# A change to a kernel

A Trainium2 kernel in raw Bass. Each change is traced through the code before it is run; then its result is given, and at the end why.

## The inputs

From the reference program:

~~~python
D_MODEL = 1024
BATCH = 1
SEQ = 1024
DEPTH = 1
D_MIX = D_MODEL
N_BRANCH = 3
LRU_HEADS = 4
LRU_BLOCK = D_MIX // LRU_HEADS
LRU_CONV_WIDTH = 4
LRU_C = 8.0
HGRN_HEADS = 8
HGRN_DK = D_MIX // HGRN_HEADS
HGRN_DV = D_MIX // HGRN_HEADS
HGRN_CHUNK = 64
GATE_CLIP = 30.0
CONF_WIDTH = 31
MEM_LEN = 256
XA_HEADS = 4
XA_HEAD_DIM = D_MODEL // XA_HEADS
D_FF = 4 * D_MODEL
EPS = 1e-6
IN_SPLIT_SIZES = (D_MIX, D_MIX,
                  D_MIX, D_MIX, D_MIX, D_MIX,
                  D_MIX, D_MIX,
                  N_BRANCH * D_MODEL)
N_IN = sum(IN_SPLIT_SIZES)
kernel_name = "hybrid_rglru_hgrn2_conformer_block"
~~~

The reference program's inputs, by name, type and shape:

~~~text
x: float32 [1, 1024, 1024]
mem: float32 [1, 256, 1024]
hgrn_lower_bounds: float32 [1, 1024]
norm_pre_mix: float32 [1, 1024]
norm_post_mix: float32 [1, 1024]
w_in: float32 [1, 1024, 11264]
lru_conv_w: float32 [1, 4, 1024]
lru_conv_b: float32 [1, 1024]
lru_wx: float32 [1, 4, 256, 256]
lru_bx: float32 [1, 1024]
lru_wa: float32 [1, 4, 256, 256]
lru_ba: float32 [1, 1024]
lru_lambda: float32 [1, 1024]
hgrn_norm_g: float32 [1, 128]
conf_dw_w: float32 [1, 31, 1024]
conf_dw_b: float32 [1, 1024]
conf_ln_g: float32 [1, 1024]
conf_ln_b: float32 [1, 1024]
w_branch: float32 [1, 3, 1024, 1024]
w_mix_out: float32 [1, 1024, 1024]
norm_pre_xa: float32 [1, 1024]
norm_post_xa: float32 [1, 1024]
mem_norm_g: float32 [1, 1024]
xa_wq: float32 [1, 1024, 1024]
xa_wkv: float32 [1, 1024, 2048]
xa_wo: float32 [1, 1024, 1024]
norm_pre_mlp: float32 [1, 1024]
norm_post_mlp: float32 [1, 1024]
mlp_w1: float32 [1, 1024, 4096]
mlp_w2: float32 [1, 4096, 1024]
~~~

## The kernel

This version passes the check below. Parts that the changes do not touch are left out, as marked.

~~~python
from contextlib import ExitStack
import concourse.bass as bass
from concourse import mybir
F32 = mybir.dt.float32
F32R = mybir.dt.float32r
U8 = mybir.dt.uint8
ACT = mybir.ActivationFunctionType
ALU = mybir.AluOpType
AX_X = mybir.AxisListType.X
P = 128
D = 1024
T = 1024
M = 256
KB = D // P
HALF = T // 2
CHUNK = 128
NCH = T // CHUNK
LEVELS = 7
CW, LW = 31, 4
# ... lines 20 to 29 left out
 LRU_BA, LRU_LAM, HG_G, CONF_B, CONF_G, CONF_LB) = range(16)
LRU_W = 16
# ... lines 32 to 36 left out
N_CONF = N_KV + 2 * KB
N_LRU = N_CONF + 2 * KB
N_HG = N_LRU + 2 * KB
N_GATE = N_HG + 4 * KB
N_BR = N_GATE + 3 * KB
N_MIX = N_BR + 2 * 3 * KB
N_Q = N_MIX + 2 * KB
N_WO = N_Q + 2 * KB
N_MLP = N_WO + 2 * KB
N_END = N_MLP + 2 * 2 * FFB * KB
W_BR = N_BR
W_MIX = W_BR + 3 * KB
W_Q = W_MIX + KB
# ... lines 50 to 55 stand in the diff
        self.eng, self.sem, self.base, self.k = eng, sem, 0, 0
    def at(self, ins):
        ins.then_inc(self.sem, 1)
        self.k += 1
        return self.base + self.k
    def wait(self, value):
        self.eng.wait_ge(self.sem, value)
    def loop(self, per, start=0):
        self.per, self.start, self.before = per, start, self.base + self.k
    def body(self, i):
        self.base, self.k = self.before + (i - self.start) * self.per, 0
    def end(self, n):
        assert self.k == self.per, (self.k, self.per)
        self.base, self.k = self.before + (n - self.start) * self.per, 0
def runs(eng, n, peel=1):
    yield from range(peel)
    with eng.Fori(peel, n) as i:
        yield i
def first(i):
    return type(i) is int and i == 0
def build(nc, xT, memT, wall, lru_gates, params, masks, ident_in, out):
    with ExitStack() as ctx:
        def sem(name):
            return ctx.enter_context(nc.semaphore(name))
        def sems(name, n=2):
            return [sem(f"{name}{i}") for i in range(n)]
        origin = -(-nc.sbuf_base // 64) * 64
        def at(name, offset, shape, dt=F32):
            return nc.alloc_sbuf_tensor_at(name, shape, dt, offset=origin + offset)
        ROW = T * 4
        HROW = HALF * 4
        ident = at("ident", 0, [P, P])
        ones = at("ones", 512, [P, P])
# ... lines 89 to 92 left out
        WGT = 1472 + 4 * KB * NP + 512 + 64
# ... lines 94 to 97 left out
        KV_SLOT = (0, 2, 1, 3)
        M0 = N_CONF // 2
        HT = WGT + 6 * ROW
# ... lines 101 to 103 left out
        CONV = HT + 16 * ROW
        PAD = CW - 1
        UB = (T + PAD + 2) * 4
        ub = [at(f"ub{p}", CONV + p * UB, [P, T + PAD]) for p in range(2)]
        sigb = at("sigb", CONV + 2 * UB, [P, T])
        cacc = [at(f"cacc{p}", CONV + 2 * UB + (1 + p) * ROW, [P, T]) for p in range(2)]
        cout = at("cout", CONV + 2 * UB + 3 * ROW, [P, T])
        gbuf = at("gbuf", CONV + 2 * UB + 4 * ROW, [P, T])
        cmu = at("cmu", CONV + 2 * UB + 5 * ROW, [P, T])
        crs = at("crs", CONV + 2 * UB + 6 * ROW, [P, T])
        ARENA = CONV + 2 * UB + 7 * ROW
# ... lines 115 to 121 stand in the diff
        mask_f = at("mask_f", ARENA + 19 * ROW, [P, LEVELS, CHUNK // 2])
        x_sb = at("x_sb", ARENA, [P, KB, T])
        mem = at("mem", ARENA + 8 * ROW, [P, KB, M])
# ... lines 125 to 153 left out
        hg = {}
        for i, name in enumerate(names):
# ... lines 156 to 168 stand in the diff
        rn = [at(f"rn{h}", ARENA + 19 * ROW + h * HROW, [P, HALF]) for h in range(2)]
        assert origin + ARENA + 20 * ROW <= nc.sbuf_usable_end, (origin + ARENA + 20 * ROW, nc.sbuf_usable_end)
        hx_hi = [at(f"hx_hi{h}", HT + h * 8 * ROW, [P, KB, HALF], F32R) for h in range(2)]
        hx_lo = [at(f"hx_lo{h}", HT + h * 8 * ROW + 4 * ROW, [P, KB, HALF], F32R) for h in range(2)]
# ... lines 173 to 175 left out
        pt_hi = at("pt_hi", HT + 10 * ROW, [P, MT, HALF], F32R)
        pt_lo = at("pt_lo", HT + 11 * ROW, [P, MT, HALF], F32R)
        ps = [ctx.enter_context(nc.psum_tensor(f"ps{u}", [P, T], F32)) for u in range(2)]
# ... lines 179 to 184 stand in the diff
        glu_d = dram("glu_d", [KB // 2, P, T])
        conv_d = dram("conv_d", [KB, P, T])
        lru_d = dram("lru_d", [KB, P, T])
        hgrn_d = dram("hgrn_d", [KB, P, T])
        gate_d = dram("gate_d", [3 * KB, P, T])
        x_d = dram("x_d", [D, T])
        branch_d = (lru_d, hgrn_d, conv_d)
        def half_pair(d, t, h):
            return d[bass.ds(t, 2), :, h * HALF:(h + 1) * HALF].rearrange("t p n -> p t n")
        def rows_pair(d, j, h):
            return d[2 * j * P:(2 * j + 2) * P, h * HALF:(h + 1) * HALF].rearrange("(t p) n -> p t n", p=P)
        def pc(c, j):
            return par[:, bass.ds(c, 1), j]
        eps = small[:, 15:16]
        def one(d, t):
            return d[bass.ds(t, 1)].rearrange("t p n -> p (t n)")
# ... lines 201 to 205 left out
        w_split = sem("w_split")
        w_high = sem("w_high")
        mm_done = sem("mm_done")
        evac = sems("evac")
        dve_step, act_step = sem("dve_step"), sem("act_step")
        exps_ready = sem("exps_ready")
        consts_ready = sem("consts_ready")
        mem_sq_done, mem_acc_done, mem_stat, mem_rt = sem("mem_sq_done"), sem("mem_acc_done"), sem("mem_stat"), sem("mem_rt")
        mem_scaled, mem_normed = sem("mem_scaled"), sem("mem_normed")
        kv_hi_done, kv_stored = sem("kv_hi_done"), sem("kv_stored")
        xsq_done, xacc_done, x_stat, x_rt = sem("xsq_done"), sem("xacc_done"), sem("x_stat"), sem("x_rt")
        h_normed, h_hi_done, h_split = sem("h_normed"), sem("h_hi_done"), sem("h_split")
        conv_done, conv_stored, glu_stored, glu_loaded = sem("conv_done"), sem("conv_stored"), sem("glu_stored"), sem("glu_loaded")
        lg_loaded, lg_split, xc_ready, xc_hi_done, lru_split = (sem(s) for s in ("lg_loaded", "lg_split", "xc_ready", "xc_hi_done", "lru_split"))
        lmm_done, lgate_done, la_ready, ldec_done, lm_ready, lmult_done, ylru_ready = (
            sem(s) for s in ("lmm_done", "lgate_done", "la_ready", "ldec_done", "lm_ready", "lmult_done", "ylru_ready"))
        ylru_stored = sem("ylru_stored")
        hsig, hsigq, hsigg, diag_done, lv_ready, lv_done, lv_free = (
            sem(s) for s in ("hsig", "hsigq", "hsigg", "diag_done", "lv_ready", "lv_done", "lv_free"))
        vtr_done, vtok_done, kr_ready, ktr_done, krt_done, ds_done, state_ready = (
            sem(s) for s in ("vtr_done", "vtok_done", "kr_ready", "ktr_done", "krt_done", "ds_done", "state_ready"))
        out_done, osq_done, oc_done, hstat_done, hrt_done, hy_ready, hy_stored, hy_free = (
            sem(s) for s in ("out_done", "osq_done", "oc_done", "hstat_done", "hrt_done", "hy_ready", "hy_stored", "hy_free"))
        gate_stored = sems("gate_stored")
        csum_ready, cmean_mm, cmean_ready, cdev_loaded, cdev_ready, cdev_sq, cvar_ready, cvar_mm, cstd_ready = (
            sem(s) for s in ("csum_ready", "cmean_mm", "cmean_ready", "cdev_loaded", "cdev_ready", "cdev_sq",
                             "cvar_ready", "cvar_mm", "cstd_ready"))
        y_loaded, y_pre, y_hi_done, y_split = (sem(s) for s in ("y_loaded", "y_pre", "y_hi_done", "y_split"))
        g_loaded, g_used, mg_ready, mg_hi_done, mg_split = (sem(s) for s in ("g_loaded", "g_used", "mg_ready", "mg_hi_done", "mg_split"))
        sq_done = sem("sq_done")
        nacc_ready, nstat_done, nrt_done = sems("nacc_ready"), sems("nstat_done"), sems("nrt_done")
        xs_loaded, x_new, xnsq_done, xn_used, x_stored = (sem(s) for s in ("xs_loaded", "x_new", "xnsq_done", "xn_used", "x_stored"))
        hn_ready, hn_hi_done, hx_split = sem("hn_ready"), sem("hn_hi_done"), sem("hx_split")
        q_hi_done, kv_loaded = sem("q_hi_done"), sem("kv_loaded")
        sc_done, nmax_ready, exp_done, p_ready, tr_done, pt_hi_done, pt_split, pv_done, o_hi_done, o_split = (
            sem(s) for s in ("sc_done", "nmax_ready", "exp_done", "p_ready", "tr_done", "pt_hi_done", "pt_split",
                             "pv_done", "o_hi_done", "o_split"))
        relu_done, ff_hi_done, ff_split, ysq_done = (sem(s) for s in ("relu_done", "ff_hi_done", "ff_split", "ysq_done"))
# ... lines 244 to 246 left out
        def _(pe):
# ... lines 248 to 251 left out
            def take(m, u):
                pe.wait_ge(w_split, 2 * (m - M0) + u + 1)
                pe.wait_ge(evac[u], m)
            def product(u, out, hi, lo, cols=slice(None)):
                for k in range(KB):
                    mm = mm3(out, w_hi[:, u, k], w_lo[:, u, k], hi[:, k, cols], lo[:, k, cols], k == 0, k == KB - 1)
                return mm
            def half_of(u, n):
                cols = slice(n * HALF, (n + 1) * HALF)
                return product(u, ps[u][:, cols], h_hi, h_lo, cols)
            def full_tile(m, u):
# ... lines 263 to 273 stand in the diff
                if n >= 2:
                    pe.wait_ge(evac[u], n // 2)
# ... lines 276 to 278 left out
            def values_tile(n):
                slot, group, pair = KV_SLOT[n % 4], (n - KB) // 4, n % 4
# ... lines 281 to 349 left out
                def product(c, ch):
                    mm = nc.tensor.matmul(xb[:, ch], hg["vtok"][:, ch], hg["attn"][:, ch], start=True, stop=c == 0)
                    if c:
                        before = slice((c - 1) * CHUNK, c * CHUNK)
                        mm = nc.tensor.matmul(xb[:, ch], hg["state"][:, before], hg["qpf"][:, ch], start=False, stop=True)
                    return mm
# ... lines 356 to 406 left out
            def all_tokens_sum(acc, ready, count, done):
                pe.wait_ge(ready, count)
                for n in range(2):
                    cols = slice(n * HALF, (n + 1) * HALF)
                    mm = nc.tensor.matmul(xa[:, cols], ones[:], acc[:, cols], start=True, stop=True)
                mm.then_inc(done, 1)
# ... lines 413 to 434 stand in the diff
            with_norm(N_MIX + KB, hx_hi[1], hx_lo[1], 0, 1)
            pe.wait_ge(hx_split, 4)
# ... lines 437 to 458 left out
            def values(h, hd):
                i = h * XA_HEADS + hd
# ... lines 461 to 466 stand in the diff
                        w = slice(t * P, (t + 1) * P)
                        mm = mm3(spare[dt], vh[:, mt, w], vl[:, mt, w], pt_hi[:, mt], pt_lo[:, mt], mt == 0, mt == MT - 1)
                    mm.then_inc(pv_done, 1)
            pe.wait_ge(kv_loaded, 64)
            for h in range(2):
# ... lines 472 to 474 left out
                for hd in range(XA_HEADS):
                    if hd + 1 < XA_HEADS:
                        scores(h, hd + 1)
# ... lines 478 to 485 stand in the diff
                pe.wait_ge(hx_split, 8 + 4 * (h + 1))
                for kind, b in MLP_ORDER:
                    if kind == "up":
# ... lines 489 to 497 stand in the diff
                        pe.wait_ge(ff_split, KB * (FFB * h + b + 1))
                        with_norm(n0, hx_hi[b % 2], hx_lo[b % 2])
# ... lines 500 to 502 left out
        def _(dve):
            v = nc.vector
            s = Steps(dve, dve_step)
            def done(ins):
                s.wait(s.at(ins))
            def low(out, full, hi):
                return v.tensor_tensor(out, full, hi.bitcast(F32), ALU.subtract)
            def scaled(out, x, gain, r):
                return v.scalar_tensor_tensor(out, x, gain, r, ALU.mult, ALU.mult)
            def newton(y, t, total, scale):
                done(v.scalar_tensor_tensor(t, total, EPS / scale, t, ALU.add, ALU.mult))
                return v.scalar_tensor_tensor(y, t, 1.5, y, ALU.subtract, ALU.mult)
            def add(out, a, b):
                return v.tensor_tensor(out, a, b, ALU.add)
            def mul(out, a, b):
                return v.tensor_tensor(out, a, b, ALU.mult)
            def sub(out, a, b):
                return v.tensor_tensor(out, a, b, ALU.subtract)
# ... lines 521 to 780 left out
                head(h)
            s.end(KB)
# ... lines 783 to 871 stand in the diff
                if j == 0:
                    ins = add(nacc[h][:], nt[:, 0], nt[:, 1])
                else:
                    done(add(nacc[h][:], nacc[h][:], nt[:, 0]))
                    ins = add(nacc[h][:], nacc[h][:], nt[:, 1])
# ... lines 877 to 910 left out
            def beside(c, q, pair):
                h = c % 2
                pair(0)
                recip(h, q)
                residual(c, (0, 1))
                pair(1)
                residual(c, (2, 3))
                pair(2)
                if c < 4:
                    recip(h, q + 1)
                    renorm(c, (0, 1))
                pair(3)
                if c < 4:
                    renorm(c, (2, 3))
            def queries_out(h, j):
# ... lines 926 to 932 stand in the diff
            beside(1, 1, lambda j: queries_out(0, j))
# ... lines 934 to 953 left out
            for h in range(2):
                softmax(h * XA_HEADS)
                for hd in range(XA_HEADS):
# ... lines 957 to 961 left out
                    for dt in range(2):
                        t = 2 * hd + dt
                        dve.wait_ge(o_hi_done, 2 * i + dt + 1)
                        low(yb_lo[h][:, t], spare[dt], yb_hi[h][:, t]).then_inc(o_split, 1)
            dve.wait_ge(x_stored, 16 * 8)
# ... lines 967 to 977 stand in the diff
                    dve.wait_ge(ff_hi_done, n + 1)
                    low(hx_lo[b % 2][:, t], sqm[:, u], hx_hi[b % 2][:, t]).then_inc(ff_split, 1)
# ... lines 980 to 1007 stand in the diff
                            else:
                                done(add(nacc[h][:], nacc[h][:], sqm[:, 0]))
                                ins = add(nacc[h][:], nacc[h][:], sqm[:, 1])
# ... lines 1011 to 1017 left out
        def _(act):
            a = nc.scalar
            s = Steps(act, act_step)
            def done(ins):
                s.wait(s.at(ins))
            def copy(out, x, scale=1.0):
                return a.activation(out, x, ACT.Copy, scale=scale)
            def rsqrt(y, t, x, scale):
                done(a.activation(y, x, ACT.Abs_reciprocal_sqrt, bias=eps, scale=scale))
                return a.activation(t, y, ACT.Square, scale=(scale / 2) ** 0.5)
# ... lines 1028 to 1130 left out
            with act.Fori(1, KB) as h:
                s.body(h)
# ... lines 1133 to 1151 stand in the diff
                        if r or not first(i):
                            act.wait_ge(gate_stored[u], 48 * i + 16 * r)
                        act.wait_ge(mm_done, 2 * m + u + 1)
# ... lines 1155 to 1194 stand in the diff
                h = c % 2
# ... lines 1196 to 1236 left out
                    normed_high(c, 3)
            def queries_high(h, j):
# ... lines 1239 to 1245 stand in the diff
            beside(1, 1, lambda j: queries_high(0, j))
            for j in range(4):
# ... lines 1248 to 1259 left out
            for h in range(2):
                exponentials(h * XA_HEADS)
                for hd in range(XA_HEADS):
# ... lines 1263 to 1269 left out
                    for dt in range(2):
                        act.wait_ge(pv_done, 2 * i + dt + 1)
                        copy(yb_hi[h][:, 2 * hd + dt], spare[dt]).then_inc(o_hi_done, 1)
# ... lines 1273 to 1289 stand in the diff
            for h in range(2):
# ... lines 1291 to 1306 stand in the diff
                                act.wait_ge(evac[u], m0 + j + 1)
                            a.activation(sqm[:], xx[h][:, 2 * j:2 * j + 2], ACT.Square).then_inc(ysq_done, 1)
# ... lines 1309 to 1324 left out
        def _(sp):
            def weights(m, u, shift=0):
                if type(m) is not int or m > M0:
                    sp.wait_ge(w_split, 2 * (m - M0) + u - 1)
                sp.dma_start(w_raw[:, u], wall[bass.ds(2 * m + u - shift, 1)].rearrange("o p n -> p (o n)")).then_inc(w_loaded[u], 16)
# ... lines 1330 to 1381 left out
            def hgrn_store(h):
                sp.wait_ge(hy_ready, h)
                sp.dma_start(one(hgrn_d, h - 1), hg["gg"][:]).then_inc(hy_stored, 16)
                sp.wait_ge(hy_stored, 16 * h)
# ... lines 1386 to 1394 left out
                    sp.sem_inc(hy_free, 1)
            def gate_store(m):
# ... lines 1397 to 1446 stand in the diff
                weight_tiles(n, n + KB, shift)
            sp.wait_ge(mm_done, N_Q + KB)
# ... lines 1449 to 1467 left out
    lx, ly, hq, hf, hi, hgate, ca, cg = (win[i] for i in range(8))
# ... lines 1469 to 1509 left out
~~~

## The check

Each version is built for the chip and then run in the instruction-level simulator with its race detector on. The run must end, and the outputs must be finite and agree with the reference within bounds. A version can fail by a data race, a semaphore race, a deadlock, NaN or inf, wrong values, a read of memory that it has not written, or a refusal by the build. The simulator fills memory that was never written with NaN and refuses most reads of bytes that still belong to an earlier tile.

## Change 1, to the kernel above

~~~diff
--- before.py
+++ after.py
@@ -50,6 +50,12 @@
 W_WO = W_Q + KB
 W_MLP = W_WO + KB
 W_END = W_MLP + 2 * FFB * KB
+BR_SPLITS = {q: (q + 4,) for q in range(20)}
+BR_SPLITS.update({4: (), 5: (8, 9), 6: (10,), 7: (11,)})
+def stage_loads(p):
+    return p + 1 if p < 8 else p + 1 - KB // 2
+def sums_to(q):
+    return 2 * sum((i // 4) % 3 > 0 for i in range(q + 1))
 MLP_ORDER = [("up", 0), ("up", 1), ("down", 0), ("up", 2), ("down", 1), ("up", 3), ("down", 2), ("down", 3)]
 class Steps:
     def __init__(self, eng, sem):
@@ -115,7 +121,8 @@
         kv_sb = [at(f"kv{i}", CONV + 2 * i * ROW, s, F32R) for i, s in
                  enumerate(([P, KB, M], [P, KB, M], [P, MT, D], [P, MT, D]))]
         macc = at("macc", CONV, [P, KB, HALF])
-        gst = at("gst", CONV + 4 * ROW, [P, 2, HALF])
+        gst = [at(f"gst{i}", (CONV + 4 * ROW, ARENA + 18 * ROW)[i], [P, 2, HALF]) for i in range(2)]
+        cdev = at("cdev", HT + 8 * ROW, [P, KB, T])
         assert 5 * ROW <= 2 * UB + 3 * ROW
         xx = [at(f"xx{h}", CONV + h * 4 * ROW, [P, KB, HALF]) for h in range(2)]
         sqm = at("sqm", ARENA - ROW, [P, 2, HALF])
@@ -156,13 +163,13 @@
             hg[name] = at(f"hg_{name}", ARENA + i * ROW, [P, T])
         hqp = [at(f"hg_qp{i}", ARENA + 7 * ROW + i * HROW, [P, HALF]) for i in range(2)]
         hg["qs"] = at("hg_qs", CONV, [P, T])
-        hg["nw"] = at("hg_nw", CONV + ROW, [P, T])
-        assert 2 * ROW <= 2 * UB
+        hg["nw"] = at("hg_nw", CONV + 2 * UB + 6 * ROW, [P, T])
+        assert ROW <= UB
         hg["oc"] = at("hg_oc", CONV + 2 * UB + ROW, [P, T])
         hg["rt"] = at("hg_rt", CONV + 2 * UB + 2 * ROW, [P, T])
         yb_hi = [at(f"yb_hi{s}", ARENA + s * 8 * ROW, [P, KB, HALF], F32R) for s in range(2)]
         yb_lo = [at(f"yb_lo{s}", ARENA + s * 8 * ROW + 4 * ROW, [P, KB, HALF], F32R) for s in range(2)]
-        yst = at("yst", ARENA + 16 * ROW, [P, 2, HALF])
+        yst = [at(f"yst{i}", ARENA + (16 + i) * ROW, [P, 2, HALF]) for i in range(2)]
         xs = at("xs", ARENA + 16 * ROW, [P, 2, HALF])
         nt = at("nt", ARENA + 17 * ROW, [P, 2, HALF])
         nacc = [at(f"nacc{h}", ARENA + 18 * ROW + h * HROW, [P, HALF]) for h in range(2)]
@@ -179,6 +186,9 @@
         xa = ctx.enter_context(nc.psum_tensor("xa", [P, T], F32))
         xb = ctx.enter_context(nc.psum_tensor("xb", [P, T], F32))
         spare = [ps[u][:, HALF:] for u in range(2)]
+        stat = [xa[:, h * HALF:(h + 1) * HALF] for h in range(2)]
+        def half_bank(u, r):
+            return ps[u][:, r * HALF:(r + 1) * HALF]
         def dram(name, shape, dt=F32):
             return nc.dram_tensor(name, shape, dt, kind="Internal").ap()
         kv_d = [dram(f"kv_d{i}", [P, 2 * T]) for i in range(4)]
@@ -263,11 +273,15 @@
                 take(m, u)
                 half_of(u, 0)
                 half_of(u, 1).then_inc(mm_done, 1)
-            def half_tiles(m0, m1, hi, lo):
-                with pe.Fori(m0, m1) as m:
-                    for u in range(2):
-                        take(m, u)
-                        product(u, ps[u][:, 0:HALF], hi, lo).then_inc(mm_done, 1)
+            def half_pair(m, r, hi, lo):
+                for u in range(2):
+                    pe.wait_ge(w_split, 2 * m + u + 1)
+                    pe.wait_ge(evac[u], max(m - 1, N_BR // 2) if type(m) is int else m - 1)
+                    product(u, half_bank(u, r), hi, lo).then_inc(mm_done, 1)
+            def half_tiles(m0, hi, lo):
+                with pe.Fori(m0 // 2, m0 // 2 + 2) as i:
+                    for r in range(2):
+                        half_pair(2 * i + r, r, hi, lo)
             def keys_tile(n):
                 slot, u = KV_SLOT[n % 4], n % 2
                 pe.wait_ge(kvw_loaded[slot], 16 * (n // 4 + 1))
@@ -413,22 +427,27 @@
             all_tokens_sum(cmu, csum_ready, KB, cmean_mm)
             for i in range(6):
                 pe.wait_ge(y_split, 4 * (i + 1))
-                half_tiles((N_BR + KB * i) // 2, (N_BR + KB * (i + 1)) // 2, yb_hi[i % 2], yb_lo[i % 2])
-                if i == 0:
-                    all_tokens_sum(crs, cvar_ready, KB, cvar_mm)
+                if i > 1:
+                    half_tiles((N_BR + KB * i) // 2, yb_hi[i % 2], yb_lo[i % 2])
+                    continue
+                for j in range(4):
+                    half_pair(N_BR // 2 + 4 * i + j, j % 2, yb_hi[i], yb_lo[i])
+                    if i and j == 0:
+                        all_tokens_sum(crs, cvar_ready, KB, cvar_mm)
             def norm_stat(h, q):
                 pe.wait_ge(nacc_ready[h], q)
-                nc.tensor.matmul(spare[h], ones[:], nacc[h][:], start=True, stop=True).then_inc(nstat_done[h], 1)
+                nc.tensor.matmul(stat[h], ones[:], nacc[h][:], start=True, stop=True).then_inc(nstat_done[h], 1)
             def with_norm(n0, hi, lo, h=None, q=None):
                 m = n0 // 2
                 if h is None:
-                    half_tiles(m, m + 4, hi, lo)
+                    half_tiles(m, hi, lo)
                     return
-                half_tiles(m, m + 1, hi, lo)
+                half_pair(m, 0, hi, lo)
                 norm_stat(h, q)
-                half_tiles(m + 1, m + 3, hi, lo)
+                half_pair(m + 1, 1, hi, lo)
+                half_pair(m + 2, 0, hi, lo)
                 norm_stat(h, q + 1)
-                half_tiles(m + 3, m + 4, hi, lo)
+                half_pair(m + 3, 1, hi, lo)
             pe.wait_ge(mg_split, 8)
             with_norm(N_MIX, hx_hi[0], hx_lo[0])
             pe.wait_ge(mg_split, 16)
@@ -461,6 +480,9 @@
                 pe.wait_ge(pt_split, i + 1)
                 if i:
                     pe.wait_ge(o_split, 2 * i)
+                else:
+                    for u in range(2):
+                        pe.wait_ge(evac[u], N_WO // 2)
                 for dt in range(2):
                     t = 2 * hd + dt
                     for mt in range(MT):
@@ -478,8 +500,10 @@
                     probs_turn(h, hd)
                     values(h, hd)
             pe.wait_ge(o_split, 8)
-            with_norm(N_WO, yb_hi[0], yb_lo[0])
+            half_pair(N_WO // 2, 0, yb_hi[0], yb_lo[0])
             pe.wait_ge(o_split, 16)
+            for j in range(1, 4):
+                half_pair(N_WO // 2 + j, j % 2, yb_hi[0], yb_lo[0])
             with_norm(N_WO + KB, yb_hi[1], yb_lo[1], 0, 3)
             for h in range(2):
                 n0 = N_MLP + h * 2 * FFB * KB
@@ -489,9 +513,10 @@
                         if b == 0 and h == 0:
                             with_norm(n0, yb_hi[h], yb_lo[h], 1, 3)
                         elif b == 0:
-                            half_tiles(n0 // 2, n0 // 2 + 1, yb_hi[h], yb_lo[h])
+                            half_pair(n0 // 2, 0, yb_hi[h], yb_lo[h])
                             norm_stat(0, 5)
-                            half_tiles(n0 // 2 + 1, n0 // 2 + 4, yb_hi[h], yb_lo[h])
+                            for j in range(1, 4):
+                                half_pair(n0 // 2 + j, j % 2, yb_hi[h], yb_lo[h])
                         else:
                             with_norm(n0, yb_hi[h], yb_lo[h])
                     else:
@@ -783,89 +808,87 @@
             scores_out(KB - 1, LEVELS)
             states(KB)
             normed_output(KB, gated_output(KB, N_GATE // 2))
-            def split_branch(idx, j):
-                q = 4 * idx + j
-                dve.wait_ge(y_loaded, 16 * q + 16)
-                t = bass.ds(2 * j, 2)
-                if idx % 3 == 2:
-                    cols = slice((idx // 3) * HALF, (idx // 3 + 1) * HALF)
-                    for u in range(2):
-                        done(sub(yst[:, u], cmu[:, cols], yst[:, u]))
-                        mul(yst[:, u], yst[:, u], crs[:, cols]).then_inc(y_pre, 1)
-                dve.wait_ge(y_hi_done, q + 1)
-                low(yb_lo[idx % 2][:, t], yst[:], yb_hi[idx % 2][:, t]).then_inc(y_split, 1)
+            def centred(p):
+                idx, j = divmod(p, 4)
+                cols = slice((idx // 3) * HALF, (idx // 3 + 1) * HALF)
+                dve.wait_ge(cdev_ready, KB)
+                for u in range(2):
+                    mul(yst[p % 2][:, u], cdev[:, 2 * j + u, cols], crs[:, cols]).then_inc(y_pre, 1)
+            def split_branch(p):
+                idx, j = divmod(p, 4)
+                dve.wait_ge(y_hi_done, p + 1)
+                low(yb_lo[idx % 2][:, 2 * j:2 * j + 2], yst[p % 2][:], yb_hi[idx % 2][:, 2 * j:2 * j + 2]).then_inc(y_split, 1)
             v.memset(ub[0][:, 0:PAD], 0.0)
             done(v.memset(crs[:], 0.0))
-            s.loop(CW)
-            with dve.Fori(0, KB // 2) as i:
-                s.body(i)
+            for i in range(KB // 2):
                 dve.wait_ge(glu_loaded, 16 * i + 16)
-                last = conv_taps(ub[0], 2 * i + 1, range(CW), s.base)
+                last = conv_taps(ub[1 - i % 2], 2 * i + 1, range(CW), s.base + s.k)
                 conv_end(i + KB // 2, True, last)
-                split_branch(0, i)
-            s.end(KB // 2)
-            dve.wait_ge(cmean_ready, 1)
-            for idx in range(6):
-                h, br = idx // 3, idx % 3
-                s.loop(2 if idx in (1, 4) else 0)
-                with dve.Fori(0, KB // 2) as j:
-                    s.body(j)
-                    if idx < 5:
-                        split_branch(idx + 1, j)
-                    if idx == 0:
-                        for u, buf in enumerate((cout, gbuf)):
-                            dve.wait_ge(cdev_loaded, 32 * j + 32)
-                            sub(buf[:], buf[:], cmu[:]).then_inc(cdev_ready, 1)
-                        for u, buf in enumerate((cout, gbuf)):
-                            dve.wait_ge(cdev_sq, 2 * j + u + 1)
-                            if u:
-                                dve.wait_ge(cvar_ready, 2 * j + 1)
-                            add(crs[:], crs[:], buf[:]).then_inc(cvar_ready, 1)
-                        dve.wait_ge(cvar_ready, 2 * j + 2)
-                    m = N_BR // 2 + 4 * idx + j
-                    q = 4 * idx + j
-                    dve.wait_ge(g_loaded, 16 * q + 16)
+                split_branch(i)
+            def mixed_low(q):
+                h, j = q // 12, q % 4
+                for u in range(2):
+                    t = 2 * j + u
+                    dve.wait_ge(mg_hi_done, KB * h + t + 1)
+                    low(hx_lo[h][:, t], macc[:, t], hx_hi[h][:, t]).then_inc(mg_split, 1)
+            for q in range(24):
+                idx, j = divmod(q, 4)
+                m = N_BR // 2 + q
+                slot = gst[q % 2]
+                for p in BR_SPLITS.get(q, ()):
+                    if (p // 4) % 3 == 2:
+                        centred(p)
+                    split_branch(p)
+                if idx == 0:
+                    if j == 0:
+                        dve.wait_ge(cmean_ready, 1)
+                    dve.wait_ge(cdev_loaded, 16 * j + 16)
                     for u in range(2):
-                        dve.wait_ge(mm_done, 2 * m + u + 1)
-                        mul(gst[:, u], ps[u][:, 0:HALF], gst[:, u]).then_inc(evac[u], 1)
-                    if idx:
-                        dve.wait_ge(g_used, 8 * idx)
+                        t = 2 * j + u
+                        sub(cdev[:, t], cmu[:], cdev[:, t]).then_inc(cdev_ready, 1)
+                dve.wait_ge(g_loaded, 16 * q + 16)
+                for u in range(2):
+                    dve.wait_ge(mm_done, 2 * m + u + 1)
+                    out_ = slot[:, u] if idx % 3 else macc[:, 2 * j + u]
+                    mul(out_, half_bank(u, q % 2), slot[:, u]).then_inc(evac[u], 1)
+                if idx % 3:
+                    if idx % 3 == 2:
+                        dve.wait_ge(g_used, sums_to(q - 4))
                     for u in range(2):
                         dve.wait_ge(evac[u], m + 1)
-                        t = bass.ds(2 * j + u, 1)
-                        if br == 0:
-                            ins = v.tensor_copy(macc[:, t], gst[:, u])
-                        else:
-                            ins = add(macc[:, t], macc[:, t], gst[:, u])
-                        ins.then_inc(g_used, 1)
-                    if br == 2:
-                        for u in range(2):
-                            t = bass.ds(2 * j + u, 1)
-                            dve.wait_ge(mg_hi_done, KB * h + 2 * j + u + 1)
-                            low(hx_lo[h][:, t], macc[:, t], hx_hi[h][:, t]).then_inc(mg_split, 1)
-                s.end(KB // 2)
+                        t = 2 * j + u
+                        add(macc[:, t], macc[:, t], slot[:, u]).then_inc(g_used, 1)
                 if idx == 0:
+                    for u, buf in enumerate((cout, gbuf)):
+                        dve.wait_ge(cdev_sq, 2 * j + u + 1)
+                        if j or u:
+                            dve.wait_ge(cvar_ready, 2 * j + u)
+                        add(crs[:], crs[:], buf[:]).then_inc(cvar_ready, 1)
+                if ((q - 1) // 4) % 3 == 2 and q:
+                    mixed_low(q - 1)
+                if q == 4:
                     dve.wait_ge(cstd_ready, 1)
                     done(newton(crs[:], cout[:], xa[:], 1.0 / D))
+            mixed_low(23)
             def sum_out(turn, h, j):
                 n = KB * turn + 2 * j
                 for u in range(2):
                     t = 2 * j + u
                     dve.wait_ge(sq_done, n + u + 1)
                     if t == KB - 1:
-                        v.tensor_copy(xx[h][:, t], ps[u][:, 0:HALF]).then_inc(evac[u], 1)
+                        v.tensor_copy(xx[h][:, t], half_bank(u, j % 2)).then_inc(evac[u], 1)
                     if t == 0:
                         ins = v.tensor_copy(nacc[h][:], sqm[:, u])
                     else:
                         ins = add(nacc[h][:], nacc[h][:], sqm[:, u])
                     if t < KB - 1:
                         done(ins)
-                        v.tensor_copy(xx[h][:, t], ps[u][:, 0:HALF]).then_inc(evac[u], 1)
+                        v.tensor_copy(xx[h][:, t], half_bank(u, j % 2)).then_inc(evac[u], 1)
                     else:
                         ins.then_inc(nacc_ready[h], 1)
             def recip(h, q):
                 dve.wait_ge(nrt_done[h], q)
-                done(newton(rn[h][:], nacc[h][:], spare[h], 1.0 / D))
+                done(newton(rn[h][:], nacc[h][:], stat[h], 1.0 / D))
             def new_squares(c, j):
                 h = c % 2
                 dve.wait_ge(xnsq_done, 4 * c + j + 1)
@@ -926,7 +949,7 @@
                 for u in range(2):
                     t = 2 * j + u
                     dve.wait_ge(q_hi_done, KB * h + t + 1)
-                    low(yb_lo[h][:, t], ps[u][:, 0:HALF], yb_hi[h][:, t]).then_inc(evac[u], 1)
+                    low(yb_lo[h][:, t], half_bank(u, j % 2), yb_hi[h][:, t]).then_inc(evac[u], 1)
             for j in range(4):
                 sum_out(0, 0, j)
             beside(0, 1, lambda j: sum_out(1, 1, j))
@@ -967,11 +990,11 @@
             for j in range(4):
                 sum_out(2, 0, j)
             beside(2, 3, lambda j: sum_out(3, 1, j))
-            def up_out(m, h, b, j):
+            def up_out(m, h, b, j, r):
                 for u in range(2):
                     n = KB * (FFB * h + b) + 2 * j + u
                     dve.wait_ge(relu_done, n + 1)
-                    mul(sqm[:, u], sqm[:, u], ps[u][:, 0:HALF]).then_inc(evac[u], 1)
+                    mul(sqm[:, u], sqm[:, u], half_bank(u, r)).then_inc(evac[u], 1)
                 for u in range(2):
                     n = KB * (FFB * h + b) + 2 * j + u
                     t = bass.ds(2 * j + u, 1)
@@ -980,28 +1003,30 @@
             def wait_sum(m):
                 for u in range(2):
                     dve.wait_ge(evac[u], m)
-            def down_out(m, h, j):
+            def down_out(m, h, j, r):
                 for u in range(2):
                     t = bass.ds(2 * j + u, 1)
                     dve.wait_ge(mm_done, 2 * m + u + 1)
-                    add(xx[h][:, t], xx[h][:, t], ps[u][:, 0:HALF]).then_inc(evac[u], 1)
+                    add(xx[h][:, t], xx[h][:, t], half_bank(u, r)).then_inc(evac[u], 1)
             for h in range(2):
                 m0 = (N_MLP + h * 2 * FFB * KB) // 2
                 for kind, b in MLP_ORDER:
                     if kind == "up" and b == 0:
                         c = 3 + h
-                        beside(c, (3, 5)[h], lambda j: up_out(m0 + j, h, b, j))
+                        beside(c, (3, 5)[h], lambda j: up_out(m0 + j, h, b, j, j % 2))
                     elif kind == "up":
-                        with dve.Fori(0, KB // 2) as j:
-                            up_out(m0 + j, h, b, j)
+                        with dve.Fori(0, KB // 4) as i:
+                            for r in range(2):
+                                up_out(m0 + 2 * i + r, h, b, 2 * i + r, r)
                     elif 0 < b < FFB - 1:
                         wait_sum(m0)
-                        with dve.Fori(0, KB // 2) as j:
-                            down_out(m0 + j, h, j)
+                        with dve.Fori(0, KB // 4) as i:
+                            for r in range(2):
+                                down_out(m0 + 2 * i + r, h, 2 * i + r, r)
                     elif b:
                         wait_sum(m0)
                         for j in range(KB // 2):
-                            down_out(m0 + j, h, j)
+                            down_out(m0 + j, h, j, j % 2)
                             dve.wait_ge(ysq_done, 4 * h + j + 1)
                             if j == 0:
                                 done(add(nacc[h][:], sqm[:, 0], sqm[:, 1]))
@@ -1133,19 +1158,19 @@
                 head(h)
             s.end(KB)
             state_keys(KB)
-            def branch_high(idx, j):
-                q, h = 4 * idx + j, idx // 3
+            def branch_high(p):
+                idx, j = divmod(p, 4)
+                y = yst[p % 2]
                 if idx % 3 == 2:
                     for u in range(2):
-                        act.wait_ge(y_pre, KB * h + 2 * j + u + 1)
+                        act.wait_ge(y_pre, KB * (idx // 3) + 2 * j + u + 1)
                         c = 2 * j + u
-                        ins = a.activation(yst[:, u], yst[:, u], ACT.Silu, bias=pc(c, CONF_LB), scale=pc(c, CONF_G))
-                        s.at(ins)
-                    s.wait(s.base + 2)
+                        last = s.at(a.activation(y[:, u], y[:, u], ACT.Silu, bias=pc(c, CONF_LB), scale=pc(c, CONF_G)))
+                    s.wait(last)
                 else:
-                    act.wait_ge(y_loaded, 16 * q + 16)
-                copy(yb_hi[idx % 2][:, bass.ds(2 * j, 2)], yst[:]).then_inc(y_hi_done, 1)
-            for i in runs(act, 4):
+                    act.wait_ge(y_loaded, 16 * stage_loads(p))
+                copy(yb_hi[idx % 2][:, 2 * j:2 * j + 2], y[:]).then_inc(y_hi_done, 1)
+            for i in range(4):
                 for r in range(3):
                     for u, buf in enumerate((sigb, gbuf)):
                         m = N_GATE // 2 + 3 * i + r
@@ -1155,40 +1180,47 @@
                         a.activation(buf[:], ps[u][:], ACT.Sigmoid).then_inc(evac[u], 1)
                         if first(i) and r == 0:
                             (output, output_norm)[u](KB)
-                branch_high(0, i)
+                    if r == 1:
+                        branch_high(i)
             act.wait_ge(cmean_mm, 1)
             copy(cmu[:], xa[:], 1.0 / D).then_inc(cmean_ready, 1)
-            for idx in range(6):
-                h = idx // 3
-                act.wait_ge(mm_done, N_BR + KB * idx)
-                s.loop(2 if idx in (1, 4) else 0)
-                with act.Fori(0, KB // 2) as j:
-                    s.body(j)
-                    if idx < 5:
-                        branch_high(idx + 1, j)
-                    if idx == 0:
-                        for u, buf in enumerate((cout, gbuf)):
-                            act.wait_ge(cdev_ready, 2 * j + u + 1)
-                            a.activation(buf[:], buf[:], ACT.Square).then_inc(cdev_sq, 1)
-                    if idx % 3 == 2:
-                        for u in range(2):
-                            t = bass.ds(2 * j + u, 1)
-                            act.wait_ge(g_used, KB * idx + 2 * j + u + 1)
-                            copy(hx_hi[h][:, t], macc[:, t]).then_inc(mg_hi_done, 1)
-                s.end(KB // 2)
+            def mixed_high(q):
+                h, j = q // 12, q % 4
+                for u in range(2):
+                    t = 2 * j + u
+                    act.wait_ge(g_used, sums_to(q - 1) + u + 1)
+                    copy(hx_hi[h][:, t], macc[:, t]).then_inc(mg_hi_done, 1)
+            for q in range(24):
+                idx, j = divmod(q, 4)
+                if idx and q % 4 == 0:
+                    act.wait_ge(mm_done, N_BR + KB * idx)
+                for p in BR_SPLITS.get(q, ()):
+                    branch_high(p)
                 if idx == 0:
+                    for u, buf in enumerate((cout, gbuf)):
+                        act.wait_ge(cdev_ready, 2 * j + u + 1)
+                        if j == 0:
+                            act.wait_ge((conv_stored, gate_stored[1])[u], (16 * KB, 16 * 3 * KB // 2)[u])
+                        else:
+                            act.wait_ge(cvar_ready, 2 * j - 1 + u)
+                        a.activation(buf[:], cdev[:, 2 * j + u], ACT.Square).then_inc(cdev_sq, 1)
+                if ((q - 1) // 4) % 3 == 2 and q:
+                    mixed_high(q - 1)
+                if q == 4:
                     act.wait_ge(cvar_mm, 1)
                     rsqrt(crs[:], cout[:], xa[:], 1.0 / D).then_inc(cstd_ready, 1)
+            mixed_high(23)
             def squares(turn, h, j):
                 m = (N_MIX, N_MIX + KB, N_WO, N_WO + KB)[turn] // 2 + j
                 if j == 0 and turn:
                     act.wait_ge(nacc_ready[1 - h], (0, 1, 1, 3)[turn])
                 for u in range(2):
                     act.wait_ge(mm_done, 2 * m + u + 1)
-                    a.activation(sqm[:, u], ps[u][:, 0:HALF], ACT.Square).then_inc(sq_done, 1)
+                    act.wait_ge(evac[u], m)
+                    a.activation(sqm[:, u], half_bank(u, j % 2), ACT.Square).then_inc(sq_done, 1)
             def norm_root(h, q):
                 act.wait_ge(nstat_done[h], q)
-                rsqrt(rn[h][:], nacc[h][:], spare[h], 1.0 / D).then_inc(nrt_done[h], 1)
+                rsqrt(rn[h][:], nacc[h][:], stat[h], 1.0 / D).then_inc(nrt_done[h], 1)
             def load_residual(c, j):
                 act.dma_start(xs[:], rows_pair(xT if c < 2 else x_d, j, c % 2)).then_inc(xs_loaded, 16)
             def new_x(c, j):
@@ -1239,7 +1271,7 @@
                 for u in range(2):
                     t = 2 * j + u
                     act.wait_ge(mm_done, N_Q + KB * h + t + 1)
-                    copy(yb_hi[h][:, t], ps[u][:, 0:HALF]).then_inc(q_hi_done, 1)
+                    copy(yb_hi[h][:, t], half_bank(u, j % 2)).then_inc(q_hi_done, 1)
             for j in range(4):
                 squares(0, 0, j)
             beside(0, 1, lambda j: squares(1, 1, j))
@@ -1273,17 +1305,17 @@
             for j in range(4):
                 squares(2, 0, j)
             beside(2, 3, lambda j: squares(3, 1, j))
-            def up_relu(m, h, b, j):
+            def up_relu(m, h, b, j, r):
                 for u in range(2):
                     n = KB * (FFB * h + b) + 2 * j + u
-                    if b == 0 and h == 0 and j == 0:
+                    if b == 0 and h == 0 and type(j) is int and j == 0:
                         act.wait_ge(nacc_ready[1], 3)
-                    elif b == 0 and j == 0:
+                    elif b == 0 and type(j) is int and j == 0:
                         act.wait_ge(nacc_ready[0], 5)
                     else:
                         act.wait_ge(ff_split, n - 1)
                     act.wait_ge(mm_done, 2 * m + u + 1)
-                    a.activation(sqm[:, u], ps[u][:, 0:HALF], ACT.Relu).then_inc(relu_done, 1)
+                    a.activation(sqm[:, u], half_bank(u, r), ACT.Relu).then_inc(relu_done, 1)
                 for u in range(2):
                     act.wait_ge(evac[u], m + 1)
                     copy(hx_hi[b % 2][:, bass.ds(2 * j + u, 1)], sqm[:, u]).then_inc(ff_hi_done, 1)
@@ -1291,16 +1323,19 @@
                 m0 = (N_MLP + h * 2 * FFB * KB) // 2
                 for kind, b in MLP_ORDER:
                     if kind == "up" and b == 0:
-                        beside(3 + h, (3, 5)[h], lambda j: up_relu(m0 + j, h, b, j))
+                        beside(3 + h, (3, 5)[h], lambda j: up_relu(m0 + j, h, b, j, j % 2))
                     elif kind == "up":
-                        with act.Fori(0, KB // 2) as j:
-                            up_relu(m0 + j, h, b, j)
+                        with act.Fori(0, KB // 4) as i:
+                            for r in range(2):
+                                up_relu(m0 + 2 * i + r, h, b, 2 * i + r, r)
                     elif b == 0:
                         act.wait_ge(x_stored, 16 * 16)
-                        with act.Fori(0, KB // 2) as j:
-                            for u in range(2):
-                                act.wait_ge(mm_done, 2 * (m0 + j) + u + 1)
-                                copy(xx[h][:, bass.ds(2 * j + u, 1)], ps[u][:, 0:HALF]).then_inc(evac[u], 1)
+                        with act.Fori(0, KB // 4) as i:
+                            for r in range(2):
+                                j = 2 * i + r
+                                for u in range(2):
+                                    act.wait_ge(mm_done, 2 * (m0 + j) + u + 1)
+                                    copy(xx[h][:, bass.ds(2 * j + u, 1)], half_bank(u, r)).then_inc(evac[u], 1)
                     elif b == FFB - 1:
                         for j in range(4):
                             for u in range(2):
@@ -1397,50 +1432,60 @@
                 for u, buf in enumerate((sigb, gbuf)):
                     sp.wait_ge(evac[u], m)
                     sp.dma_start(one(gate_d, 2 * m - 2 + u - N_GATE), buf[:]).then_inc(gate_stored[u], 16)
-            def load_branch(idx, j):
-                sp.dma_start(yst[:], half_pair(branch_d[idx % 3], 2 * j, idx // 3)).then_inc(y_loaded, 16)
+            def load_branch(p):
+                idx, j = divmod(p, 4)
+                if p >= 2:
+                    sp.wait_ge(y_split, p - 1)
+                sp.dma_start(yst[p % 2][:], half_pair(branch_d[idx % 3], 2 * j, idx // 3)).then_inc(y_loaded, 16)
             def odd_conv_store(i):
                 sp.wait_ge(conv_done, KB // 2 + i)
                 sp.dma_start(one(conv_d, 2 * i - 1), cout[:]).then_inc(conv_stored, 16)
-            for i in runs(sp, KB // 2):
-                for r in range(3):
-                    m = N_GATE // 2 + 3 * i + r
-                    for u in range(2):
-                        weights(m, u)
-                    if r or not first(i):
-                        gate_store(m)
-                    if r == (2 if first(i) else 0):
-                        if first(i):
-                            hgrn_store(KB)
-                        else:
-                            odd_conv_store(i)
-                            sp.wait_ge(y_split, i)
-                        sp.wait_ge(csum_ready, KB // 2 + i)
-                        sp.dma_start(ub[0][:, PAD:], one(glu_d, i)).then_inc(glu_loaded, 16)
-                        load_branch(0, i)
-            for idx in range(6):
-                h, br = idx // 3, idx % 3
-                for j in runs(sp, KB // 2, peel=1 if idx == 0 else 0):
-                    for u in range(2):
-                        weights(N_BR // 2 + 4 * idx + j, u, 24 * h)
-                    if idx == 0 and first(j):
-                        gate_store(N_BR // 2)
-                        odd_conv_store(KB // 2)
-                        sp.wait_ge(csum_ready, KB)
+            def load_glu(i):
+                sp.dma_start(ub[1 - i % 2][:, PAD:], one(glu_d, i)).then_inc(glu_loaded, 16)
+            sp.wait_ge(glu_stored, 16 * KB // 2)
+            load_glu(0)
+            sp.wait_ge(evac[1], N_GATE // 2 - 1)
+            load_glu(1)
+            for g in range(12):
+                m = N_GATE // 2 + g
+                for u in range(2):
+                    weights(m, u)
+                if g:
+                    gate_store(m)
+                if g == 2:
+                    hgrn_store(KB)
+                    load_branch(0)
+                    load_branch(1)
+                if g in (4, 7, 10):
+                    i = g // 3
+                    odd_conv_store(i)
+                    load_branch(i + 1)
+                    if i < 3:
+                        load_glu(i + 1)
+            for q in range(24):
+                idx, j = divmod(q, 4)
+                m = N_BR // 2 + q
+                for u in range(2):
+                    weights(m, u, 24 * (idx // 3))
+                if q == 0:
+                    gate_store(m)
+                elif q > 1:
+                    if (q - 2) // 4 % 3:
+                        sp.wait_ge(g_used, sums_to(q - 2))
+                    else:
                         for u in range(2):
-                            sp.wait_ge(gate_stored[u], 16 * 3 * KB // 2)
-                        sp.wait_ge(conv_stored, 16 * KB)
-                    else:
-                        sp.wait_ge(g_used, 2 * (4 * idx + j))
-                    sp.dma_start(gst[:], half_pair(gate_d, KB * br + 2 * j, h)).then_inc(g_loaded, 16)
-                    if idx == 0:
-                        if not first(j):
-                            sp.wait_ge(cvar_ready, 2 * j)
-                        for u, buf in enumerate((cout, gbuf)):
-                            sp.dma_start(buf[:], one(conv_d, 2 * j + u)).then_inc(cdev_loaded, 16)
-                    if idx < 5:
-                        sp.wait_ge(y_split, 4 * (idx + 1) + j)
-                        load_branch(idx + 1, j)
+                            sp.wait_ge(evac[u], m - 1)
+                for u in range(2):
+                    sp.wait_ge(gate_stored[u], 16 * (4 * (idx % 3) + j + 1))
+                sp.dma_start(gst[q % 2][:], half_pair(gate_d, KB * (idx % 3) + 2 * j, idx // 3)).then_inc(g_loaded, 16)
+                if q == 0:
+                    odd_conv_store(KB // 2)
+                    sp.wait_ge(conv_stored, 16 * KB)
+                    for c in range(KB // 2):
+                        sp.dma_start(cdev[:, 2 * c:2 * c + 2], conv_d[2 * c:2 * c + 2].rearrange("t p n -> p t n")).then_inc(cdev_loaded, 16)
+                p = q + 5
+                if p < 20 and (p // 4) % 3 < 2:
+                    load_branch(p)
             shift = 24
             for n in (N_MIX, N_MIX + KB, N_Q, N_Q + KB):
                 shift += KB if n in (N_MIX + KB, N_Q + KB) else 0
~~~

### Trace

1. Hunks in diff order.
- Tables `BR_SPLITS`, `stage_loads`, `sums_to`: indices for 24 branch turns.
- `gst` and `yst` become two slots each. `cdev` is 8 rows at HT+8*ROW. `hg_nw` moves onto `crs`.
- `stat` is two halves of `xa`. `half_bank(u, r)` is either 2 KiB half of `ps[u]`.
- PE: `half_tiles` is rebuilt over a new `half_pair(m, r, hi, lo)` with waits on `w_split` and `evac`. The branch, norm, WO and MLP calls follow.
- DVE: `centred`, `split_branch`, two-slot glu, a 24-turn loop, and `half_bank` reads.
- ACT: `branch_high(p)`, a 24-turn loop, an added `evac` wait in `squares`, and `half_bank` reads.
- SP: glu, branch and gate loads run ahead, and `cdev` is loaded in four DMAs on `cdev_loaded`.

2. Tables. `BR_SPLITS` gives p=4..7 at q=0..3, none at 4, p=8,9 at 5, 10 at 6, 11 at 7, and then q+4 up to p=23 at q=19. Each p from 4 to 23 occurs once, and p=0..3 come in the gate loop. The loads are p=0..7 and 12..19, and `stage_loads(12)` is 9, the ninth load. The tables agree.

3. Memory. `cdev` spans HT+8*ROW to HT+16*ROW, ending exactly at CONV. It is loaded after `gate_store(N_BR // 2)` has waited `evac[u]` >= N_BR//2, so every gate product has finished by then. Its last reader is `centred(23)` at q=19. The overlapping `hx_hi[1]` is first written by `mixed_high(20)`, which waits `g_used` >= `sums_to(19) + 1`, so a later DVE add orders it. `gst[1]` overlies `nacc`; `mixed_low(23)` waits for ACT's copy, which follows the last sum, before `sum_out` writes `nacc`. The last readers of `hg_qs` and `hg_nw` are in lines left out.

4. PSUM. `ps[u]` is 4 KiB per partition, hence two banks. Product m goes to half m%2 while the DVE reads product m-1 in the other half. Before writing m, the PE waits `evac[u]` >= m-1, meaning tile m-2, which used that half, is out. Within the branch section the opening clamp to N_BR//2 covers the full-width gate tiles. The `stat` halves lie in separate banks of `xa`, and `crs` uses `xa` only after `cmean_ready`.

5. The variance chain at q=4. The DVE needs `mm_done` of pair N_BR//2+4, which the PE issues before `all_tokens_sum(crs, ...)`. `cvar_ready` reaches 8 at q=3, then ACT passes `cvar_mm`, and the DVE passes `cstd_ready`. This part has no cycle, provided the products themselves run.

6. Do they? The old and unchanged `take` reads
`pe.wait_ge(w_split, 2 * (m - M0) + u + 1)`
and the new `half_pair` reads
`pe.wait_ge(w_split, 2 * m + u + 1)`.
M0 is missing. It would be harmless only if M0 were 0 or if callers passed a shifted m. The calls pass `N_BR // 2 + 4 * i + j`, `m = n0 // 2` and `N_WO // 2`, all absolute. The `evac` wait beside it is absolute, as are the DVE's `mm_done` waits at 2*m+u+1 with m = N_BR//2 + q.

7. The value of M0. `M0 = N_CONF // 2` and `N_CONF = N_KV + 2 * KB`. The definition of N_KV is left out, but `keys_tile(n)` uses n from zero (`n // 4 + 1` for its load count, `evac[u], n // 2`), and `values_tile` uses `(n - KB) // 4`. The memory tiles are therefore 0 to 15, N_KV is 0, N_CONF is 16 and M0 is 8. Those tiles have their own `kvw_loaded` and do not count in `w_split`.

8. The counter's scale. SP's unchanged helper, in `weights`, waits `w_split` >= `2 * (m - M0) + u - 1` before loading tile (m, u), and `take`, still used by the full tiles, waits 2*(m-M0)+u+1 for it. So after tile (m, u) is split, the count is 2*(m-8)+u+1. With B = N_BR//2, the first branch product asks for 2B+1. That value arises only when tile (B+8, 0) has been split.

9. Can the weight stream run eight pairs ahead? Follow SP:
- q=0: `weights(B, 0..1)`, then gate, conv and `cdev` work.
- q=1: `weights(B+1, ...)`, then the second `gst` load.
- q=2: `weights(B+2, ...)`, then, as (q-2)//4%3 is 0, `sp.wait_ge(evac[u], m - 1)` with m = B+2, so `evac[u]` >= B+1.

That `evac` increment comes from the DVE's mul of product B, which waits `mm_done` >= 2B+1 and so needs the very product the PE is withholding. SP can supply at most tiles up to B+2, giving `w_split` at most 2*(B+2-8)+2 = 2B-10. The PE needs 2B+1. The count stays at least 11 short even if `w_hi` and `w_lo` had unlimited room. The splitter's own lines are left out and cannot close that gap.

10. Does everything reach this point? `full_tile` still uses `take`, so conv, LRU, HGRN and gate products run. The PE then does the `cmu` sum, passes `y_split` >= 4, and stops in `half_pair(B, 0, ...)` at u=0. The DVE stops at q=0 on `mm_done`, ACT on later work from the DVE, and SP at its q=2 `evac` wait at the latest. This is a closed cycle on every schedule.

11. A second suspicion concerns DMA counts. `load_branch(0)` and `load_branch(1)` go out together on `y_loaded`, and ACT waits 16 for the first. The four `cdev` loads share `cdev_loaded`, with waits at 16*j+16; the two glu loads and the `gst` loads are similar. The Trainium skill's DMA page says two DMAs in flight on one semaphore can fill each other's count, so a partial landing could pass the wait. Under that rule this is a possible fault, dependent on timing and on how the detector treats DMAs of one issuing queue. It could be reported before the stall.

12. Operands. The new `half_bank` reads have one PSUM input each, with fp32 SBUF as the other, and the `cdev` and `crs` operands are in SBUF. `newton` reads `stat[h]` as its only PSUM input. No refusal appears.

13. Weighing. The missing M0 in `half_pair` stalls the first branch product on every schedule, because SP's supply is capped by an evacuation of that same product. The shared DMA semaphores come earlier in program order but are only possibly reported. The forecast is a hang, with a semaphore race as the alternative.

Verdict before the run: it deadlocks (chance of passing: 3 in 100).

### Result

The version failed with a semaphore race.

~~~text
SemaphoreRace: Activation (I-10011) waits for semaphore $185 y_loaded >= 16, which can be met by SP (I-11818) (incremented it to 16) and also by SP (I-11819) (incremented it to 32): on hardware the wait may pass after either.
~~~

## Trying a fix

Step 11 found it: SP's `load_branch(0)` and `load_branch(1)` are I-11818 and I-11819, either able to satisfy Activation's wait I-10011 for 16 on $185 `y_loaded`. Each slot needs its own counter, as do `glu_loaded`, `g_loaded` and `cdev_loaded`. Step 6's missing `M0` needs mending too.

~~~diff
--- before.py
+++ after.py
@@ -226,5 +226,5 @@
         xsq_done, xacc_done, x_stat, x_rt = sem("xsq_done"), sem("xacc_done"), sem("x_stat"), sem("x_rt")
         h_normed, h_hi_done, h_split = sem("h_normed"), sem("h_hi_done"), sem("h_split")
-        conv_done, conv_stored, glu_stored, glu_loaded = sem("conv_done"), sem("conv_stored"), sem("glu_stored"), sem("glu_loaded")
+        conv_done, conv_stored, glu_stored, glu_loaded = sem("conv_done"), sem("conv_stored"), sem("glu_stored"), sems("glu_loaded")
         lg_loaded, lg_split, xc_ready, xc_hi_done, lru_split = (sem(s) for s in ("lg_loaded", "lg_split", "xc_ready", "xc_hi_done", "lru_split"))
         lmm_done, lgate_done, la_ready, ldec_done, lm_ready, lmult_done, ylru_ready = (
@@ -238,9 +238,11 @@
             sem(s) for s in ("out_done", "osq_done", "oc_done", "hstat_done", "hrt_done", "hy_ready", "hy_stored", "hy_free"))
         gate_stored = sems("gate_stored")
-        csum_ready, cmean_mm, cmean_ready, cdev_loaded, cdev_ready, cdev_sq, cvar_ready, cvar_mm, cstd_ready = (
-            sem(s) for s in ("csum_ready", "cmean_mm", "cmean_ready", "cdev_loaded", "cdev_ready", "cdev_sq",
+        cdev_loaded = sems("cdev_loaded", KB // 2)
+        csum_ready, cmean_mm, cmean_ready, cdev_ready, cdev_sq, cvar_ready, cvar_mm, cstd_ready = (
+            sem(s) for s in ("csum_ready", "cmean_mm", "cmean_ready", "cdev_ready", "cdev_sq",
                              "cvar_ready", "cvar_mm", "cstd_ready"))
-        y_loaded, y_pre, y_hi_done, y_split = (sem(s) for s in ("y_loaded", "y_pre", "y_hi_done", "y_split"))
-        g_loaded, g_used, mg_ready, mg_hi_done, mg_split = (sem(s) for s in ("g_loaded", "g_used", "mg_ready", "mg_hi_done", "mg_split"))
+        y_loaded, g_loaded = sems("y_loaded"), sems("g_loaded")
+        y_pre, y_hi_done, y_split = (sem(s) for s in ("y_pre", "y_hi_done", "y_split"))
+        g_used, mg_ready, mg_hi_done, mg_split = (sem(s) for s in ("g_used", "mg_ready", "mg_hi_done", "mg_split"))
         sq_done = sem("sq_done")
         nacc_ready, nstat_done, nrt_done = sems("nacc_ready"), sems("nstat_done"), sems("nrt_done")
@@ -276,5 +278,5 @@
             def half_pair(m, r, hi, lo):
                 for u in range(2):
-                    pe.wait_ge(w_split, 2 * m + u + 1)
+                    pe.wait_ge(w_split, 2 * (m - M0) + u + 1)
                     pe.wait_ge(evac[u], max(m - 1, N_BR // 2) if type(m) is int else m - 1)
                     product(u, half_bank(u, r), hi, lo).then_inc(mm_done, 1)
@@ -822,5 +824,5 @@
             done(v.memset(crs[:], 0.0))
             for i in range(KB // 2):
-                dve.wait_ge(glu_loaded, 16 * i + 16)
+                dve.wait_ge(glu_loaded[i % 2], 16 * (i // 2) + 16)
                 last = conv_taps(ub[1 - i % 2], 2 * i + 1, range(CW), s.base + s.k)
                 conv_end(i + KB // 2, True, last)
@@ -843,9 +845,9 @@
                     if j == 0:
                         dve.wait_ge(cmean_ready, 1)
-                    dve.wait_ge(cdev_loaded, 16 * j + 16)
+                    dve.wait_ge(cdev_loaded[j], 16)
                     for u in range(2):
                         t = 2 * j + u
                         sub(cdev[:, t], cmu[:], cdev[:, t]).then_inc(cdev_ready, 1)
-                dve.wait_ge(g_loaded, 16 * q + 16)
+                dve.wait_ge(g_loaded[q % 2], 16 * (q // 2) + 16)
                 for u in range(2):
                     dve.wait_ge(mm_done, 2 * m + u + 1)
@@ -1169,5 +1171,5 @@
                     s.wait(last)
                 else:
-                    act.wait_ge(y_loaded, 16 * stage_loads(p))
+                    act.wait_ge(y_loaded[p % 2], 16 * ((stage_loads(p) + 1) // 2))
                 copy(yb_hi[idx % 2][:, 2 * j:2 * j + 2], y[:]).then_inc(y_hi_done, 1)
             for i in range(4):
@@ -1437,10 +1439,10 @@
                 if p >= 2:
                     sp.wait_ge(y_split, p - 1)
-                sp.dma_start(yst[p % 2][:], half_pair(branch_d[idx % 3], 2 * j, idx // 3)).then_inc(y_loaded, 16)
+                sp.dma_start(yst[p % 2][:], half_pair(branch_d[idx % 3], 2 * j, idx // 3)).then_inc(y_loaded[p % 2], 16)
             def odd_conv_store(i):
                 sp.wait_ge(conv_done, KB // 2 + i)
                 sp.dma_start(one(conv_d, 2 * i - 1), cout[:]).then_inc(conv_stored, 16)
             def load_glu(i):
-                sp.dma_start(ub[1 - i % 2][:, PAD:], one(glu_d, i)).then_inc(glu_loaded, 16)
+                sp.dma_start(ub[1 - i % 2][:, PAD:], one(glu_d, i)).then_inc(glu_loaded[i % 2], 16)
             sp.wait_ge(glu_stored, 16 * KB // 2)
             load_glu(0)
@@ -1470,4 +1472,5 @@
                 if q == 0:
                     gate_store(m)
+                    sp.wait_ge(csum_ready, KB)
                 elif q > 1:
                     if (q - 2) // 4 % 3:
@@ -1478,10 +1481,11 @@
                 for u in range(2):
                     sp.wait_ge(gate_stored[u], 16 * (4 * (idx % 3) + j + 1))
-                sp.dma_start(gst[q % 2][:], half_pair(gate_d, KB * (idx % 3) + 2 * j, idx // 3)).then_inc(g_loaded, 16)
+                sp.dma_start(gst[q % 2][:], half_pair(gate_d, KB * (idx % 3) + 2 * j, idx // 3)).then_inc(g_loaded[q % 2], 16)
                 if q == 0:
                     odd_conv_store(KB // 2)
                     sp.wait_ge(conv_stored, 16 * KB)
+                    sp.wait_ge(gate_stored[0], 16 * 3 * KB // 2)
                     for c in range(KB // 2):
-                        sp.dma_start(cdev[:, 2 * c:2 * c + 2], conv_d[2 * c:2 * c + 2].rearrange("t p n -> p t n")).then_inc(cdev_loaded, 16)
+                        sp.dma_start(cdev[:, 2 * c:2 * c + 2], conv_d[2 * c:2 * c + 2].rearrange("t p n -> p t n")).then_inc(cdev_loaded[c], 16)
                 p = q + 5
                 if p < 20 and (p // 4) % 3 < 2:
~~~

Each counter now has one load in flight, its slot's next load following the earlier wait; `M0` matches SP's scale. `csum_ready` holds `gst[0]` until the last convolution has left `cacc`, and `gate_stored[0]` protects `sigb` from `macc`. Neither wait closes a cycle: the convolution's loads are already issued. Six more semaphores are needed, probably within the 256 on the core, of which some are reserved. Early overlays such as `hg_qs` under `ub[0]` rest on left-out lines and could hide another race, so passing is only somewhat likelier than not. Chance of passing: 60 in 100.

The patched version failed with a data race.

~~~text
RaceCondition: Single-core race (core 0)
WRITE(yst0_138) without proper synchronization with prior op READ(yst0_138) which is DVE instruction #1051, but this WRITE is only synchronized with DVE instructions through #1050.
Prior Instruction I-7978 : DVE TensorTensor wait:S[y_hi_done]>=19 out=[dt.float32r@yb_lo0_136_set+2048:[[4096, 128], [1, 1024]]] in=[dt.float32@yst0_138_set:[[1024, 128], [1, 1024]], dt.float32@yb_hi0_134_set+2048:[[4096, 128], [1, 1024]]] op=AluOpType.subtract  update:S[y_split]++1
Current Instruction I-7992 : DVE TensorTensor wait:S[cdev_ready]>=8 out=[dt.float32@yst0_138_set:[[1024, 128], [1, 512]]] in=[dt.float32@cdev_78_set+512:[[8192, 128], [1, 512]], dt.float32@crs_70_set+512:[[1024, 128], [1, 512]]] op=AluOpType.mult  update:S[y_pre]++1
~~~

### A second try, on top of the first

The first fault is gone, and one it hid now shows. I-7978, waiting for `y_hi_done` >= 19, is `split_branch(18)` at q=14, reading `yst[0]`; I-7992 is `centred(20)` at q=16, overwriting it. Both run on the DVE, whose own order does not count as synchronization. For idx 3, products go straight to `macc`, so the own waits on `evac` and `g_used` are skipped. At q=15 the DVE learns through `mm_done` only that q=13's products finished, fitting #1050, just before read #1051. The change's two-slot `centred` dropped the old self-wait. It must wait for the split of p-2, which makes `y_split` p-1, here 19. Waiting inside `centred` covers every p; the earlier turns q=5 to 7 had other waits.

~~~diff
--- before.py
+++ after.py
@@ -815,4 +815,5 @@
                 cols = slice((idx // 3) * HALF, (idx // 3 + 1) * HALF)
                 dve.wait_ge(cdev_ready, KB)
+                dve.wait_ge(y_split, p - 1)
                 for u in range(2):
                     mul(yst[p % 2][:, u], cdev[:, 2 * j + u, cols], crs[:, cols]).then_inc(y_pre, 1)
~~~

Split p-2 precedes `centred(p)` in the DVE's program, so the wait always ends and covers the read. The later overwrites of `macc` at q=12 to 15 are reached through `evac` and `mm_done`, and `nacc` over `gst[1]` through `mg_hi_done`. What remains is the unexercised norm, attention and MLP part: `stat` in `xa` against left-out score lines is the main risk. Counts there recompute correctly, so a pass is likelier than not. Chance of passing: 72 in 100.

The patched version passed the check.

The run confirms the two slots: per-slot counters, `M0` and the `y_split` wait pass together, though not on a chip. The patch cures both reported faults, giving up overlap: `gst[0]` waits for `csum_ready`, `cdev` for `gate_stored[0]`. No run tested either wait alone, and the first rests on the left-out `conv_end`. "dropped the old self-wait" blames the wrong wait: that `done(sub(...))` made the overwrite itself; its preceding `y_loaded` wait ordered it.

## Why change 1 failed

With DMA loads in flight on one semaphore, a wait for a count is safe only if each of their uncounted increments is ordered after it, or after the increments it counts. Two loads in flight have neither order, so a chip could copy a partly landed `yst[0]`. Before, each load after the first waited for `y_split`. That also ordered the overwrite that the second run reports: the check does not take the DVE's program order as synchronization for an overwrite, but `y_loaded` carried the split's completion back to the DVE.

The trace in hindsight. Step 11 called the pair only possible, depending on timing and on how the detector treats one queue, and step 13 ranked it below the hang. The printed code settles the order. No wait separates the two loads, so the ambiguity exists on every schedule. ACT must also pass `branch_high(0)` inside the gate loop before `y_split` can reach 4, which the PE awaits ahead of its first `half_pair`. The race is therefore met before the stall. The DMA page says that completion is not FIFO per issuing engine, so one queue was no protection.

The missing `M0` of steps 6 to 10 is a separate fault, masked here; its hang was not run. The recount holds, given M0 = 8, which rests on step 7's inference that N_KV, defined in a left-out line, is 0: supply 2B-10 against 2B+1, short by 11. The patched version has `2 * (m - M0) + u + 1` and lacks that fault.

The trace did not ask what orders the writes of `centred` after the earlier reads of the same `yst` slot. With no load for those pieces, no DMA wait did, and the second run showed it.

To carry over. When loads are made to run ahead into two slots, check for each wait whether a second DMA on its semaphore can be issued both before that wait has passed and before the DMAs it counts have completed, especially where a guard such as `if p >= 2` skips the first two. Then, if the engines meet that wait before the hang, rank the race first. Where a load is removed, check also which overwrites its wait had ordered.
